# A change to a kernel

A Trainium2 kernel in Tile for eight cores. Each change is traced through the code before it is run; then its result is given, and at the end why.

## The inputs

From the reference program:

~~~python
D_MODEL = 1024
BATCH = 1
SEQ = 256
DEPTH = 2
HEAD_DIM = 64
MIX_WIDTH = D_MODEL
N_HEADS_A = (MIX_WIDTH // 2) // (2 * HEAD_DIM)
DV_A = 2 * HEAD_DIM
N_HEADS_B = (MIX_WIDTH // 2) // HEAD_DIM
DILATED_PATTERNS = ((128, 1), (512, 4), (2048, 16))
N_HEADS_C = (MIX_WIDTH // 2) // HEAD_DIM
MOBA_BLOCK = 256
MOBA_TOPK = 3
MOBA_Q_CHUNK = 16
N_HEADS_D = (MIX_WIDTH // 2) // HEAD_DIM
FORGET_BIAS_INIT = 4.0
Q_BLOCK = 128
NUM_BUCKETS = 32
MAX_DISTANCE = 128
N_BIAS_HEADS = max(N_HEADS_A + N_HEADS_B, N_HEADS_C)
D_FF = -(-8 * D_MODEL // (3 * 256)) * 256
LN_EPS = 1e-5
DEEPNORM_ALPHA = (2 * DEPTH) ** 0.25
DEEPNORM_BETA = (8 * DEPTH) ** -0.25
ATTN_SCALE = HEAD_DIM ** -0.5
AB_SIZES = [N_HEADS_A * 2 * HEAD_DIM, N_HEADS_A * 2 * HEAD_DIM, N_HEADS_A * DV_A,
            N_HEADS_B * HEAD_DIM, N_HEADS_B * HEAD_DIM, N_HEADS_B * HEAD_DIM]
CD_SIZES = [N_HEADS_C * HEAD_DIM] * 3 + [N_HEADS_D * HEAD_DIM] * 3 + [N_HEADS_D]
IN_AB = sum(AB_SIZES)
def setup_float32(seed: int = 0) -> dict:
    key = jax.random.key(0)
    ks = jax.random.split(key, 15)
    n_even = (DEPTH + 1) // 2
    n_odd = DEPTH // 2
    nrm = lambda k, shape, std: jax.random.normal(k, shape, f32) * std
    return {
        "x": nrm(ks[0], (BATCH, SEQ, D_MODEL), 1.0),
        "c": nrm(ks[1], (BATCH, D_MODEL), 1.0),
        "rel_bias": nrm(ks[2], (NUM_BUCKETS, N_BIAS_HEADS), 0.5),
        "w_ada": nrm(ks[3], (DEPTH, D_MODEL, 6 * D_MODEL), 0.1 * D_MODEL ** -0.5),
        "b_ada": nrm(ks[4], (DEPTH, 6 * D_MODEL), 0.01),
        "ln_g": 1.0 + nrm(ks[5], (DEPTH, 2, D_MODEL), 0.01),
        "ln_b": nrm(ks[6], (DEPTH, 2, D_MODEL), 0.01),
        "w_in_ab": nrm(ks[7], (n_even, D_MODEL, IN_AB), D_MODEL ** -0.5),
        "diff_lambda": nrm(ks[8], (n_even, 4, HEAD_DIM), 0.1),
        "diff_subln_g": 1.0 + nrm(ks[9], (n_even, DV_A), 0.01),
        "w_in_cd": nrm(ks[10], (n_odd, D_MODEL, IN_CD), D_MODEL ** -0.5),
        "forget_b": FORGET_BIAS_INIT + nrm(ks[11], (n_odd, N_HEADS_D), 0.5),
        "w_o": nrm(ks[12], (DEPTH, MIX_WIDTH, D_MODEL), DEEPNORM_BETA * MIX_WIDTH ** -0.5),
        "w_ffn_in": nrm(ks[13], (DEPTH, D_MODEL, 2 * D_FF), D_MODEL ** -0.5),
        "w_ffn_out": nrm(ks[14], (DEPTH, D_FF, D_MODEL), DEEPNORM_BETA * D_FF ** -0.5),
    }
def setup_float32(seed=0):
    import zlib
    import numpy as np
    out = dict(_drawn_inputs(seed))
    spreads = {}
    factors = {'b_ada': 4.064, 'ln_g': 2.671, 'ln_b': 2.732, 'diff_subln_g': 28.063, 'forget_b': 32.632}
    for name, (base, spread) in spreads.items():
        noise = np.random.default_rng([zlib.crc32(name.encode()), seed]).standard_normal(out[name].shape)
        drawn = base * np.exp(spread * noise) if base else spread * noise
        out[name] = jnp.asarray(drawn.astype(out[name].dtype))
    for name, factor in factors.items():
        out[name] = (out[name] * factor).astype(out[name].dtype)
    return out
def setup_inputs():
    return {k: jnp.asarray(v).astype(jnp.bfloat16) for k, v in setup_float32(0).items()}
~~~

## The kernel

This version passes the check below. Parts that the changes do not touch are left out, as marked.

~~~python
import math
from contextlib import ExitStack
import numpy as np
import ml_dtypes
import concourse.bass as bass
from concourse import mybir
BF = mybir.dt.bfloat16
F32 = mybir.dt.float32
ACT = mybir.ActivationFunctionType
ALU = mybir.AluOpType
AX = mybir.AxisListType
NEG = -1.0e30
EPS = 1e-5
ALPHA = 4.0 ** 0.25
ALLC = ("core_a", "core_b", "hbm")
KT = 8
def input_shard_spec():
    return {
        "c": (None, ALLC),
        "w_ada": (None, ALLC, None),
        "w_o": (None, ALLC, None),
        "w_ffn_out": (None, ALLC, None),
    }
# ... lines 24 to 29 left out
def _tables():
    bf = ml_dtypes.bfloat16
    onehot = np.zeros((35, 384), np.float32)
# ... lines 33 to 38 left out
        onehot[_bucket(d), i] = 1.0
# ... lines 40 to 62 left out
    common = np.zeros((128, 386), np.float32)
    common[:, 0:128] = np.eye(128)
    common[:, 128:256] = np.eye(128)[::-1]
    common[:, 256:384] = 1.0 / 1024
    common[0, 384] = -1.0
    common[1, 385] = 1.0
    tri = (np.arange(256)[None, :] >= np.arange(128)[:, None]).astype(np.float32)
    return oh.astype(bf), blob.astype(bf), common.astype(bf), tri.astype(bf)
def kernel(tc, ins, outs):
    nc = tc.nc
# ... lines 73 to 78 left out
    g_dram = nc.dram_tensor("g_dram", [32, 384], BF)
    ET = mybir.EngineType
    with ExitStack() as st:
        P = st.enter_context(tc.sbuf_pool(name="sb", bufs=1))
        PA = st.enter_context(tc.psum_pool(name="pa", bufs=4))
        PB = st.enter_context(tc.psum_pool(name="pb", bufs=4))
        cnt = [0]
        def T(shape, dt, name, tag=None, bufs=1):
            if tag is None:
                return P.tile(shape, dt, name=name)
            return P.tile(shape, dt, name=name, tag=tag, bufs=bufs)
        def pa(dt=F32, n=512):
            cnt[0] += 1
            return PA.tile([128, n], dt, name=f"pa{cnt[0]}", tag="a")
        def pb(dt=F32, n=512):
            cnt[0] += 1
            return PB.tile([128, n], dt, name=f"pb{cnt[0]}", tag="b")
        mm = nc.tensor.matmul
        def after(ld, trig):
            tc.add_manual_dep(ld.ins, trig.ins.name,
                              mybir.DependencyInfo(mybir.DependencyClass.Sync, mybir.DependencyReason.DATA),
                              reason="bulk load behind the send")
            return ld
        ADA = (16, 8, 24, 16, 32)
        adaS = [T([128, n], F32, f"adaS{i}") for i, n in enumerate(ADA)]
# ... lines 104 to 118 left out
        def send(dst, src, **kw):
            s = cc.sems[semi[0]]
            semi[0] += 1
            n = cc.remote_dma_broadcast_einops(dst[:], src[:], remote_sem=s, **kw)
            trig = cc.last_trigger
            cc.wait_inc(s, n, acquire=[dst[:]])
            return trig
# ... lines 126 to 129 left out
        wada = [T([128, 6144], BF, f"wada{l}") for l in range(2)]
        common = T([128, 386], BF, "common")
        rb = T([32, 12], BF, "rb")
        onehot = T([35, 416], BF, "onehot")
        xt = T([128, 2, 1024], BF, "xt")
# ... lines 135 to 143 left out
        ident, antid, ones = common[:, 0:128], common[:, 128:256], common[:, 256:384]
# ... lines 145 to 147 left out
        epsc = T([128, 1], F32, "epsc")
        nc.gpsimd.memset(epsc[:], EPS)
        lw = T([35, 32], BF, "lw")
        nc.gpsimd.memset(lw[0:32, 24:32], 0.0)
        nc.gpsimd.tensor_copy(out=lw[0:32, 0:8].rearrange("p (h i) -> p h i", i=2), in_=rb[:, 0:4].unsqueeze(2).to_broadcast([32, 4, 2]))
        nc.gpsimd.tensor_copy(out=lw[0:32, 8:16], in_=rb[:, 4:12])
        nc.gpsimd.tensor_copy(out=lw[0:32, 16:24], in_=rb[:, 0:8])
        nc.gpsimd.tensor_copy(out=lw[32:35, :], in_=onehot[32:35, 384:416])
        pid = nc.sync.partition_id()
        colA = pid * 128 + (pid // 4) * 1024
        nc.sync.dma_start(out=xt[:], in_=ins["x"][0].rearrange("(t p) f -> p t f", p=128))
        wq = [T([128, 3, 8, 128], BF, f"wq{l}") for l in range(2)]
        def load_win(l, j):
            w = ins["w_in_ab" if l == 0 else "w_in_cd"][0].rearrange("(k p) n -> p k n", p=128)
            return nc.sync.dma_start(out=wq[l][:, j], in_=w[:, :, bass.ds(colA + 512 * j, 128)])
        sc_bf = T([128, 1], BF, "sc_bf")
        nc.scalar.activation(sc_bf[:], cT[:], ACT.Silu)
        nc.scalar.preload_act_table_set("natural_log_exp_and_others")
        ada = [T([128, 48], F32, f"ada{l}") for l in range(2)]
        lastmm = [None]
        def ada_part(i, l, j0, n):
            ps = pb()
            for j in range(n):
                lastmm[0] = mm(ps[:, j:j + 1], lhsT=wada[l][:, (j0 + j) * 128:(j0 + j + 1) * 128], rhs=sc_bf[:], start=True, stop=True)
            nc.vector.tensor_copy(out=adaS[i][:], in_=ps[:, 0:n])
            return send(adaR[i], adaS[i], repeat="R p f -> S p R f")
        def ada_fin(i, l, j0, n):
            nc.vector.tensor_reduce(out=ada[l][:, j0:j0 + n], in_=adaR[i][:].rearrange("p r n -> p n r"), axis=AX.X, op=ALU.add)
            nc.vector.tensor_tensor(out=ada[l][:, j0:j0 + n], in0=ada[l][:, j0:j0 + n], in1=badaT[:, 48 * l + j0:48 * l + j0 + n], op=ALU.add)
        ada_part(0, 0, 0, 16)
        after(load_win(0, 0), lastmm[0])
        load_win(0, 1)
        load_win(0, 2)
        qz = [[T([128, 256], BF, f"qz{l}{i}") for i in range(2)] for l in range(2)]
        for l in range(2):
            nc.gpsimd.memset(qz[l][0][64:128, :], 0.0)
            nc.gpsimd.memset(qz[l][1][0:64, :], 0.0)
        V1 = [T([128, 2, 128], BF, f"V1{i}") for i in range(2)]
        for i in range(2):
            nc.gpsimd.memset(V1[i][:], 0.0)
# ... lines 188 to 190 left out
        mm(pg[0:32, 0:384], lhsT=lw[:, :], rhs=onehot[:, 0:384], start=True, stop=True)
        gsb = T([32, 384], BF, "gsb")
        nc.scalar.copy(out=gsb[:], in_=pg[0:32, 0:384])
        nc.scalar.dma_start(out=g_dram[:, :], in_=gsb[:])
        nc.sync.dma_start(out=wada[0][:, 2048:3072], in_=ins["w_ada"][0][:, 2048:3072])
        Tr = T([128, 4, 256], BF, "Tr")
        gh = g_dram[bass.ds(pid * 2, 1), :]
        for l in range(2):
            gh = g_dram[bass.ds(pid * 2 + 16 * l, 1), :]
            nc.sync.dma_start(out=Tr[:, 2 * l:2 * l + 2], in_=bass.AP(gh.tensor, gh.offset, [[1, 128], [384, 2], [1, 256]]))
        xo = T([32, 1024], BF, "xo")
        nc.sync.dma_start(out=xo[:], in_=ins["x"][0][bass.ds(pid * 32, 32), :])
        blob = T([128, 258], BF, "blob")
        nc.sync.dma_start(out=blob[:], in_=blob_d[bass.ds(pid, 1), :, :].rearrange("a p f -> p (a f)"))
# ... lines 205 to 213 left out
        nc.sync.dma_start(out=fgb[:], in_=ins["forget_b"][0:1, bass.ds(col2, 2)].to_broadcast([128, 2]))
        tri = T([128, 256], BF, "tri")
        nc.sync.dma_start(out=tri[:], in_=tri_d[:, :])
        wg = [T([128, 2, 8, 352], BF, f"wg{l}") for l in range(2)]
        wf = [T([128, 3, 1024], BF, f"wf{l}") for l in range(2)]
        wfd = T([128, 8, 2], BF, "wfd")
        def load_wg(l, j, k0, k1):
            w = ins["w_ffn_in"][l].rearrange("(k p) n -> p k n", p=128)
            return nc.sync.dma_start(out=wg[l][:, j, k0:k1], in_=w[:, k0:k1, bass.ds(pid * 352 + 2816 * j, 352)])
        def load_wf(l):
            a = nc.sync.dma_start(out=wf[l][:, 0:2], in_=ins["w_ffn_out"][l][0:256].rearrange("(k p) n -> p k n", p=128))
            b = nc.sync.dma_start(out=wf[l][0:96, 2], in_=ins["w_ffn_out"][l][256:352])
            return a, b
        load_wg(0, 0, 0, 8)
        load_wg(0, 1, 0, 4)
        pt = pb(BF, 1024)
        badaT = T([128, 96], F32, "badaT")
        lnT = T([128, 64], F32, "lnT")
        nc.tensor.transpose(pt[:, 0:96], rows[0:96, :], ident[0:96, 0:96])
        nc.tensor.transpose(pt[:, 96:160], rows2[:, :], ident[0:64, 0:64])
        nc.scalar.copy(out=badaT[:], in_=pt[:, 0:96])
        nc.scalar.copy(out=lnT[:], in_=pt[:, 96:160])
        xps = [pa(BF, 1024) for _ in range(2)]
        for k in range(8):
            for t in range(2):
                o = (k % 4) * 256 + t * 128
                nc.tensor.transpose(xps[k // 4][:, o:o + 128], xt[:, t, k * 128:(k + 1) * 128], ident)
        def dummy(n):
            if n <= 0:
                return
            d = pa()
            for _ in range(n):
                mm(d[:, 0:384], lhsT=ident, rhs=common[:, 0:384], start=True, stop=True)
        ada_fin(0, 0, 0, 16)
        sc1p = T([128, 8], F32, "sc1p")
        nc.vector.tensor_scalar(out=sc1p[:], in0=ada[0][:, 8:16], scalar1=1.0, scalar2=None, op0=ALU.add)
        h0 = T([128, 8, 256], BF, "h0")
        for k in (0, 4, 1, 5, 2, 6, 3, 7):
            src = xps[k // 4][:, (k % 4) * 256:(k % 4 + 1) * 256]
            if k < 4:
                nc.vector.tensor_scalar(out=h0[:, k], in0=src, scalar1=sc1p[:, k:k + 1], scalar2=ada[0][:, k:k + 1], op0=ALU.mult, op1=ALU.add)
            else:
                nc.scalar.activation(h0[:, k], src, ACT.Identity, bias=ada[0][:, k:k + 1], scale=sc1p[:, k:k + 1])
        pm = T([128, 2], F32, "pm")
        nc.gpsimd.tensor_copy(out=pm[:], in_=common[:, 384:386])
        isA32 = T([128, 2], F32, "isA32")
# ... lines 260 to 281 left out
        def modvec(idx, l, sh0, sc0):
            G = T([128, 8], F32, f"G{idx}")
            B = T([128, 8], F32, f"B{idx}")
            GB = T([128, 8, 2], BF, f"GB{idx}")
            g, b = lnT[:, idx * 8:idx * 8 + 8], lnT[:, 32 + idx * 8:32 + idx * 8 + 8]
            nc.vector.scalar_tensor_tensor(out=G[:], in0=ada[l][:, sc0:sc0 + 8], scalar=1.0, in1=g, op0=ALU.add, op1=ALU.mult)
            nc.vector.scalar_tensor_tensor(out=B[:], in0=ada[l][:, sc0:sc0 + 8], scalar=1.0, in1=b, op0=ALU.add, op1=ALU.mult)
            nc.vector.tensor_copy(out=GB[:, :, 0], in_=G[:])
            nc.vector.tensor_tensor(out=GB[:, :, 1], in0=B[:], in1=ada[l][:, sh0:sh0 + 8], op=ALU.add)
            return G, GB
        def gate(idx, l, g0):
            t = T([128, 8], F32, f"gate{idx}")
            nc.vector.tensor_scalar(out=t[:], in0=ada[l][:, g0:g0 + 8], scalar1=1.0, scalar2=None, op0=ALU.add)
            return t
        def y_send(idx, hf):
            return send(yR[idx][hf], yS[idx][hf], rearrange="R p S f -> S p R f")
        def ysnew(idx):
            yS[idx] = [T([128, 8, 128], BF, f"yS{idx}{h}", f"yS{h}", 2) for h in range(2)]
# ... lines 300 to 319 left out
        def crow_ffn(l, GB):
            pc = pb()
            for j in range(3):
                w = 128 if j < 2 else 96
                for u in range(2):
                    c = 2 * (2 * j + u)
                    for k in range(8):
                        mm(pc[0:w, c:c + 2], lhsT=wg[l][:, u, k, 128 * j:128 * j + w], rhs=GB[:, k, :], start=(k == 0), stop=(k == 7))
            cs = T([128, 12], BF, f"csf{l}")
            nc.scalar.copy(out=cs[:, 0:8], in_=pc[:, 0:8])
            nc.scalar.copy(out=cs[0:96, 8:12], in_=pc[0:96, 8:12])
            return crow_out(l, cs, (128, 128, 128, 128, 96, 96), f"cF{l}")
        def crow_qkv(GB):
            pc = pb()
            for j in range(3):
                for k in range(8):
                    mm(pc[:, 2 * j:2 * j + 2], lhsT=wq[1][:, j, k, :], rhs=GB[:, k, :], start=(k == 0), stop=(k == 7))
            for k in range(8):
                mm(pc[0:2, 6:8], lhsT=GB[:, k, :], rhs=wfd[:, k, :], start=(k == 0), stop=(k == 7))
            cs = T([128, 6], BF, "csq")
            cff = T([2, 2], BF, "cff")
            nc.scalar.copy(out=cs[:], in_=pc[:, 0:6])
            nc.scalar.copy(out=cff[:], in_=pc[0:2, 6:8])
            cF, offs = crow_out(1, cs, (128, 128, 128), "cQ")
            return cF, cff
        def rows_in(idx):
            rb2 = T([2, 256], BF, f"rowsB{idx}")
            nc.scalar.copy(out=rb2[:].rearrange("p (r t) -> p r t", t=32), in_=stR[idx][0:2, :, 32:64])
            return rb2
        def v3(ap):
            return ap.rearrange("p (r t) -> p r t", t=32)
        def attention(l, rhs, lhs, gtf, idx, korder, crow=None, mid1=None, mid2=None):
            pq, pk = pb(), pb()
            S = [pa(), pa()]
            for i in range(2):
                tr = Tr[:, 2 * l + i]
                mm(S[i][:, 0:128], lhsT=antid, rhs=tr[:, 128:256], start=True, stop=False)
                mm(S[i][:, 128:384], lhsT=antid, rhs=tr[:, 0:256], start=False, stop=False)
            kT = T([128, 256], BF, f"kT{l}")
            def proj(dst, j):
                for n, k in enumerate(korder):
                    mm(dst[:, 0:256], lhsT=wq[l][:, j, k, :], rhs=rhs(k), start=(n == 0), stop=(n == 7 and l == 0))
            def vproj(pv):
                for t in range(2):
                    for n, k in enumerate(korder):
                        mm(pv[:, 128 * t:128 * t + 128], lhsT=lhs(k, t), rhs=wq[l][:, 2, k, :], start=(n == 0), stop=(n == 7 and l == 0))
                    if l == 1:
                        mm(pv[:, 128 * t:128 * t + 128], lhsT=rwB[0:2, 128 * t:128 * t + 128], rhs=cF[0:2, 256:384], start=False, stop=True)
            if l == 1:
                cF, cff = crow
                rst = stR[idx - 1][:, :, 0:32]
                pf = pb()
                proj(pk, 1)
                for t in range(2):
                    for n, k in enumerate(korder):
                        mm(pf[:, 2 * t:2 * t + 2], lhsT=lhs(k, t), rhs=wfd[:, k, :], start=(n == 0), stop=False)
                    if t == 0:
                        rwB = rows_in(idx - 1)
                        rrow = T([1, 256], F32, "rrow")
                        nc.scalar.copy(out=v3(rrow[:]), in_=stR[idx - 1][0:1, :, 0:32])
                        proj(pq, 0)
                    mm(pf[:, 2 * t:2 * t + 2], lhsT=rwB[0:2, 128 * t:128 * t + 128], rhs=cff[:, :], start=False, stop=True)
                for t in range(2):
                    mm(pf[:, 4 + t:5 + t], lhsT=rrow[0:1, 128 * t:128 * t + 128], rhs=onesf[0:1, 0:1], start=True, stop=True)
# ... lines 384 to 394 left out
                nc.scalar.activation(fa[:], fa[:], ACT.Exp, scale=-1.0)
                nc.scalar.activation(fa[:], fa[:], ACT.Ln, bias=1.0)
                nc.vector.tensor_tensor(out=v3(kT[:]), in0=v3(pk[:, 0:256]), in1=rst, op=ALU.mult)
                for i in range(2):
                    p0 = 64 * i
                    nc.vector.scalar_tensor_tensor(out=v3(qz[l][i][p0:p0 + 64, :]), in0=v3(pq[p0:p0 + 64, 0:256]), scalar=0.125, in1=rst[p0:p0 + 64], op0=ALU.mult, op1=ALU.mult)
                    if i == 0:
                        nc.vector.tensor_scalar(out=fm[:], in0=fx[:], scalar1=0.0, scalar2=None, op0=ALU.min)
                        nc.vector.tensor_tensor(out=fm[:], in0=fa[:], in1=fm[:], op=ALU.subtract)
                        nc.vector.tensor_scalar(out=fm[:], in0=fm[:], scalar1=isA32[:, 1:2], scalar2=None, op0=ALU.mult)
                        nc.vector.tensor_copy(out=fh[:, 0], in_=fm[:])
                        nc.vector.tensor_tensor(out=fh[:, 1], in0=fm[:], in1=fh[:, 0], op=ALU.subtract)
            else:
                proj(pq, 0)
                for i in range(2):
                    p0 = 64 * i
                    nc.scalar.activation(qz[l][i][p0:p0 + 64, :], pq[p0:p0 + 64, 0:256], ACT.Copy, scale=0.125)
                proj(pk, 1)
                nc.vector.tensor_copy(out=kT[:], in_=pk[:, 0:256])
            for i in range(2):
                s = S[i]
                mm(s[:, 128:384], lhsT=qz[l][i][:, 128:256], rhs=kT[:, 0:256], start=False, stop=False)
                mm(s[:, 0:128], lhsT=qz[l][i][:, 0:128], rhs=kT[:, 0:128], start=False, stop=(l == 0))
            if l == 1:
                for i in range(2):
                    s = S[i]
                    for a in range(2):
                        f0 = fh[:, a, 0, i:i + 1].to_broadcast([128, 128])
                        f1 = fh[:, a, 1, i:i + 1].to_broadcast([128, 128])
                        mm(s[:, 128:384], lhsT=f0, rhs=tri[:, 0:256], start=False, stop=False)
                        mm(s[:, 256:384], lhsT=f1, rhs=tri[:, 0:128], start=False, stop=False)
                        mm(s[:, 0:128], lhsT=f0, rhs=tri[:, 0:128], start=False, stop=(a == 1))
            if mid1 is not None:
                mid1()
            pv = pb()
            vproj(pv)
            pr = T([128, 2, 384], BF, f"prob{l}")
            mx = T([128, 4], F32, f"mx{l}")
            den = T([128, 4], F32, f"den{l}")
            rden = T([128, 4], F32, f"rden{l}")
            dg = T([128, 4, 128], BF, f"dg{l}")
            pv3 = pv[:, 0:256].rearrange("p (t c) -> p t c", t=2)
            units = [(0, 1, 128, 384), (1, 1, 128, 384), (0, 0, 0, 128), (1, 0, 0, 128)]
            for (i, b, c0, c1) in units:
                e = 2 * i + b
                nc.vector.tensor_reduce(out=mx[:, e:e + 1], in_=S[i][:, c0:c1], axis=AX.X, op=ALU.max, negate=True)
                nc.scalar.activation(pr[:, i, c0:c1], S[i][:, c0:c1], ACT.Exp, bias=mx[:, e:e + 1], accum_out=den[:, e:e + 1])
            def unit_diag(n):
                (i, b, c0, c1) = units[n]
                e = 2 * i + b
                nc.vector.reciprocal(out=rden[:, e:e + 1], in_=den[:, e:e + 1])
                nc.vector.tensor_scalar(out=dg[:, e, :], in0=ident, scalar1=rden[:, e:e + 1], scalar2=None, op0=ALU.mult)
            if l == 0:
                V = [T([128, 2, 128], BF, f"V0{i}") for i in range(2)]
                def vmask(i, msk):
                    nc.vector.tensor_tensor(out=V[i][:], in0=pv3, in1=msk.unsqueeze(1).to_broadcast([128, 2, 128]), op=ALU.mult)
# ... lines 451 to 456 left out
            else:
                V = V1
                for n in range(4):
                    unit_diag(n)
                for t in range(2):
                    for i in range(2):
                        nc.scalar.activation(V[i][:, t, 64 * i:64 * i + 64], pv[:, 128 * t + 64 * i:128 * t + 64 * i + 64], ACT.Identity, scale=rcol[:, t:t + 1])
            dummy(3)
            PT = T([128, 2, 384], BF, f"PT{l}")
            ptp = [pa(), pa()]
            for b in (1, 2, 0):
                for i in range(2):
                    mm(ptp[i][:, 128 * b:128 * (b + 1)], lhsT=pr[:, i, 128 * b:128 * (b + 1)], rhs=dg[:, 2 * i + (b > 0), :], start=True, stop=True)
            nc.vector.tensor_copy(out=PT[:, 0], in_=ptp[0][:, 0:384])
            nc.scalar.copy(out=PT[:, 1], in_=ptp[1][:, 0:384])
            dummy(2)
            po = pb()
            for i in range(2):
                mm(po[:, 0:256], lhsT=V[i][:, 0], rhs=PT[:, i, 0:256], start=(i == 0), stop=False)
                mm(po[:, 128:256], lhsT=V[i][:, 1], rhs=PT[:, i, 256:384], start=False, stop=(i == 1))
            OT = T([128, 256], BF, f"OT{l}")
            if l == 0:
                sq = T([128, 256], BF, "sq")
                nc.scalar.activation(sq[:], po[:, 0:256], ACT.Square)
                dummy(2)
                pms = pb()
                mm(pms[:, 0:256], lhsT=ones, rhs=sq[:], start=True, stop=True)
                mid2()
                rs = T([128, 256], F32, "rs")
                nc.scalar.activation(rs[:], pms[:, 0:256], ACT.Ln, scale=8.0, bias=epsc[:, 0:1])
                nc.scalar.activation(rs[:], rs[:], ACT.Exp, scale=mhalf[:, 0:1])
# ... lines 488 to 500 left out
                if q % 2 == 1:
                    trig = y_send(idx, q // 2)
            return trig
        def ffn(l, rhs, gt, idx, crow, mid=None):
            cF, offs = crow
            rst = stR[idx - 1][:, :, 0:32]
            act = T([128, 3, 256], BF, f"act{l}", "act")
            gus = [pb() for _ in range(3)]
            rwB = rows_in(idx - 1)
            for hf in range(2):
                for j in range(3):
                    w = 128 if j < 2 else 96
                    gu = gus[j]
                    for u in range(2):
# ... lines 515 to 526 left out
                        nc.vector.tensor_tensor(out=v3(us[0:w]), in0=v3(gu[0:w, 256:512]), in1=rst[0:w], op=ALU.mult)
                        nc.vector.tensor_tensor(out=act[0:w, j], in0=tt[0:w], in1=us[0:w], op=ALU.mult)
            nc.scalar.preload_act_table_set("natural_log_exp_and_others")
            if mid is not None:
                mid()
            ysnew(idx)
            yp = [pa() for _ in range(4)]
            def ymm(m, j):
                w = 128 if j < 2 else 96
                mm(yp[m // 2][:, 256 * (m % 2):256 * (m % 2 + 1)], lhsT=wf[l][0:w, j, 128 * m:128 * (m + 1)], rhs=act[0:w, j],
                   start=(j == 0 and m % 2 == 0), stop=(j == 2 and m % 2 == 1))
# ... lines 538 to 552 left out
            eng.tensor_tensor(out=xr[idx][:, 1], in0=xf, in1=xr[idx][:, 0], op=ALU.subtract)
        def bc(v):
            return v.unsqueeze(2).to_broadcast([128, v.shape[1], 32])
        def ln_sums(idx, gap):
            ps = [pb(), pb()]
            for h in range(2):
                for a in range(2):
                    mm(ps[h][:, 0:128], lhsT=ident, rhs=xr[idx][:, a, 128 * h:128 * (h + 1)], start=(a == 0), stop=False)
            res = gap() if gap is not None else None
            return ps, res
        def ln_stats(idx, ps, G):
            zz = T([128, 8, 2, 32], BF, f"zz{idx}", "zz", 2)
            sp = pb()
# ... lines 566 to 584 left out
        def ln_mid(idx, ps, G):
            stt, var, trig = ln_stats(idx, ps, G)
            lv = T([128, 32], F32, f"lv{idx}", "lv", 2)
            sd = T([128, 32], F32, f"sd{idx}", "sd", 2)
            rstd = stS[idx][:, 0:32]
            nm = T([128, 32], F32, f"nm{idx}", "nm", 2)
            nc.vector.tensor_scalar(out=nm[:], in0=stt[:, 0:32], scalar1=pm[:, 0:1], scalar2=None, op0=ALU.mult)
            nc.scalar.activation(lv[:], var[:], ACT.Ln, bias=epsc[:, 0:1])
            nc.scalar.activation(sd[:], lv[:], ACT.Exp, scale=0.5)
            nc.scalar.activation(rstd, lv[:], ACT.Exp, scale=-0.5)
            nc.vector.scalar_tensor_tensor(out=stS[idx][:, 32:64], in0=sd[:], scalar=pm[:, 1:2], in1=nm[:], op0=ALU.mult, op1=ALU.add)
            trig = send(stR[idx], stS[idx], repeat="R p f -> S p R f")
            zc = T([128, 8, 32], F32, f"zc{idx}", "zc", 2)
            for h in range(2):
                zp = ps[h][:, 0:128].rearrange("p (m t) -> p m t", m=4)
                nc.vector.tensor_tensor(out=zc[:, 4 * h:4 * h + 4], in0=zp, in1=stt[:, 0:32].unsqueeze(1).to_broadcast([128, 4, 32]), op=ALU.subtract)
            ga, ba = gbA[idx]
            nc.gpsimd.tensor_tensor(out=zc[:], in0=zc[:], in1=rstd.unsqueeze(1).to_broadcast([128, 8, 32]), op=ALU.mult)
            nc.gpsimd.tensor_tensor(out=zc[:], in0=zc[:], in1=bc(ga), op=ALU.mult)
            nc.gpsimd.tensor_tensor(out=zc[:], in0=zc[:], in1=bc(ba), op=ALU.add)
            split_res(idx + 1, zc[:].rearrange("p m t -> p (m t)"), nc.gpsimd)
            return trig
        def ln_last(idx, ps):
# ... lines 608 to 621 left out
            for h in range(2):
# ... lines 623 to 629 left out
                nc.sync.dma_start(out=out[0].rearrange("(r p) f -> p r f", p=32)[:, :, 512 * h:512 * (h + 1)], in_=oR[h][:])
        def hrhs(idx):
            return lambda k: hR[idx][k // 4][:, :, (k % 4) * 32:(k % 4 + 1) * 32]
        def hlhs(idx):
            hc = T([128, 8, 256], BF, f"hc{idx}")
            for h in range(2):
                nc.vector.tensor_copy(out=hc[:, 4 * h:4 * h + 4].rearrange("p k (r t) -> p k r t", t=32),
                                      in_=hR[idx][h][:].rearrange("p r (k t) -> p k r t", t=32))
            return lambda k, t: hc[:, k, 128 * t:128 * (t + 1)]
        def mid1():
            lam_part()
            ada_part(1, 0, 16, 8)
        def mid2():
            ada_part(2, 0, 24, 24)
            pxo = pb(BF, 1024)
            for k in range(8):
                nc.tensor.transpose(pxo[:, k * 32:(k + 1) * 32], xo[:, k * 128:(k + 1) * 128], ident[0:32, 0:32])
            xf = T([128, 256], F32, "xf0")
            nc.vector.tensor_scalar(out=xf[:], in0=pxo[:, 0:256], scalar1=ALPHA, scalar2=None, op0=ALU.mult)
            split_res(0, xf[:], nc.gpsimd)
        def gt00():
            ada_fin(1, 0, 16, 8)
            return gate("00", 0, 16)
        KO0 = (0, 4, 1, 5, 2, 6, 3, 7)
        KO = tuple(range(8))
        trig = attention(0, lambda k: h0[:, k, :], lambda k, t: h0[:, k, 128 * t:128 * (t + 1)], gt00, 0, KO0, None, mid1, mid2)
        after(load_wg(0, 1, 4, 8), trig)
        ada_fin(2, 0, 24, 24)
        G0, GB0 = modvec(0, 0, 24, 32)
        gt01 = gate("01", 0, 40)
        ps, _ = ln_sums(0, None)
        trig = ln_mid(0, ps, G0)
        cF0 = crow_ffn(0, GB0)
        nc.scalar.preload_act_table_set("silu_and_others")
        for ld in load_wf(0):
            after(ld, trig)
        nc.sync.dma_start(out=wada[1][:, 0:2048], in_=ins["w_ada"][1][:, 0:2048])
        load_win(1, 1)
        nc.sync.dma_start(out=wfd[:], in_=ins["w_in_cd"][0].rearrange("(k p) n -> p k n", p=128)[:, :, bass.ds(col2 + 3072, 2)])
        load_win(1, 0)
        load_win(1, 2)
        mod1 = {}
        def midf():
            ada_part(3, 1, 0, 16)
        ffn(0, hrhs(0), gt01, 1, cF0, midf)
        ada_fin(3, 1, 0, 16)
        G1, GB1 = modvec(1, 1, 0, 8)
        ps, cQ = ln_sums(1, lambda: crow_qkv(GB1))
        trig = ln_mid(1, ps, G1)
        after(nc.sync.dma_start(out=wada[1][:, 2048:6144], in_=ins["w_ada"][1][:, 2048:6144]), trig)
        nc.sync.dma_start(out=wo[1][:], in_=ins["w_o"][1])
        load_wg(1, 0, 0, 8)
        load_wg(1, 1, 0, 4)
        mv = {}
        def mid1b():
            ada_part(4, 1, 16, 32)
        def gt10():
            ada_fin(4, 1, 16, 32)
            mv["g"] = gate("10", 1, 16)
            return mv["g"]
        trig = attention(1, hrhs(1), hlhs(1), gt10, 2, KO, cQ, mid1b)
        after(load_wg(1, 1, 4, 8), trig)
        G2, GB2 = modvec(2, 1, 24, 32)
        gt11 = gate("11", 1, 40)
        ps, _ = ln_sums(2, None)
        trig = ln_mid(2, ps, G2)
        for ld in load_wf(1):
            after(ld, trig)
        cF1 = crow_ffn(1, GB2)
        nc.scalar.preload_act_table_set("silu_and_others")
        ffn(1, hrhs(2), gt11, 3, cF1)
        ps, _ = ln_sums(3, None)
        ln_last(3, ps)
~~~

## The check

Each version is built for the chip and then run in the instruction-level simulator with its race detector on. The run must end, and the outputs must be finite and agree with the reference within bounds. A version can fail by a data race, a semaphore race, a deadlock, NaN or inf, wrong values, a read of memory that it has not written, or a refusal by the build. The simulator fills memory that was never written with NaN and refuses most reads of bytes that still belong to an earlier tile. Tile gives a tile its slot at its first write; tiles of one tag take their slots in the order in which the code first writes them, while other ready work may be reordered; a deadlock over slots is found when the kernel is built.

## Change 1, to the kernel above

~~~diff
--- before.py
+++ after.py
@@ -66,7 +66,7 @@
     common[:, 256:384] = 1.0 / 1024
     common[0, 384] = -1.0
     common[1, 385] = 1.0
-    tri = (np.arange(256)[None, :] >= np.arange(128)[:, None]).astype(np.float32)
+    tri = (np.arange(256)[None, :] >= np.arange(128)[:, None]).astype(np.float32) * -1.0
     return oh.astype(bf), blob.astype(bf), common.astype(bf), tri.astype(bf)
 def kernel(tc, ins, outs):
     nc = tc.nc
@@ -148,11 +148,11 @@
         epsc = T([128, 1], F32, "epsc")
         nc.gpsimd.memset(epsc[:], EPS)
         lw = T([35, 32], BF, "lw")
-        nc.gpsimd.memset(lw[0:32, 24:32], 0.0)
-        nc.gpsimd.tensor_copy(out=lw[0:32, 0:8].rearrange("p (h i) -> p h i", i=2), in_=rb[:, 0:4].unsqueeze(2).to_broadcast([32, 4, 2]))
-        nc.gpsimd.tensor_copy(out=lw[0:32, 8:16], in_=rb[:, 4:12])
-        nc.gpsimd.tensor_copy(out=lw[0:32, 16:24], in_=rb[:, 0:8])
-        nc.gpsimd.tensor_copy(out=lw[32:35, :], in_=onehot[32:35, 384:416])
+        nc.vector.memset(lw[0:32, 24:32], 0.0)
+        nc.vector.tensor_copy(out=lw[0:32, 0:8].rearrange("p (h i) -> p h i", i=2), in_=rb[:, 0:4].unsqueeze(2).to_broadcast([32, 4, 2]))
+        nc.vector.tensor_copy(out=lw[0:32, 8:16], in_=rb[:, 4:12])
+        nc.vector.tensor_copy(out=lw[0:32, 16:24], in_=rb[:, 0:8])
+        nc.vector.tensor_copy(out=lw[32:35, :], in_=onehot[32:35, 384:416])
         pid = nc.sync.partition_id()
         colA = pid * 128 + (pid // 4) * 1024
         nc.sync.dma_start(out=xt[:], in_=ins["x"][0].rearrange("(t p) f -> p t f", p=128))
@@ -165,23 +165,21 @@
         nc.scalar.preload_act_table_set("natural_log_exp_and_others")
         ada = [T([128, 48], F32, f"ada{l}") for l in range(2)]
         lastmm = [None]
-        def ada_part(i, l, j0, n):
+        def ada_mm(i, l, j0, n):
             ps = pb()
             for j in range(n):
                 lastmm[0] = mm(ps[:, j:j + 1], lhsT=wada[l][:, (j0 + j) * 128:(j0 + j + 1) * 128], rhs=sc_bf[:], start=True, stop=True)
-            nc.vector.tensor_copy(out=adaS[i][:], in_=ps[:, 0:n])
+            return ps
+        def ada_out(i, ps):
+            nc.vector.tensor_copy(out=adaS[i][:], in_=ps[:, 0:ADA[i]])
             return send(adaR[i], adaS[i], repeat="R p f -> S p R f")
+        def ada_part(i, l, j0, n):
+            return ada_out(i, ada_mm(i, l, j0, n))
         def ada_fin(i, l, j0, n):
             nc.vector.tensor_reduce(out=ada[l][:, j0:j0 + n], in_=adaR[i][:].rearrange("p r n -> p n r"), axis=AX.X, op=ALU.add)
             nc.vector.tensor_tensor(out=ada[l][:, j0:j0 + n], in0=ada[l][:, j0:j0 + n], in1=badaT[:, 48 * l + j0:48 * l + j0 + n], op=ALU.add)
         ada_part(0, 0, 0, 16)
         after(load_win(0, 0), lastmm[0])
-        load_win(0, 1)
-        load_win(0, 2)
-        qz = [[T([128, 256], BF, f"qz{l}{i}") for i in range(2)] for l in range(2)]
-        for l in range(2):
-            nc.gpsimd.memset(qz[l][0][64:128, :], 0.0)
-            nc.gpsimd.memset(qz[l][1][0:64, :], 0.0)
         V1 = [T([128, 2, 128], BF, f"V1{i}") for i in range(2)]
         for i in range(2):
             nc.gpsimd.memset(V1[i][:], 0.0)
@@ -191,13 +189,15 @@
         mm(pg[0:32, 0:384], lhsT=lw[:, :], rhs=onehot[:, 0:384], start=True, stop=True)
         gsb = T([32, 384], BF, "gsb")
         nc.scalar.copy(out=gsb[:], in_=pg[0:32, 0:384])
-        nc.scalar.dma_start(out=g_dram[:, :], in_=gsb[:])
-        nc.sync.dma_start(out=wada[0][:, 2048:3072], in_=ins["w_ada"][0][:, 2048:3072])
+        nc.sync.dma_start(out=g_dram[:, :], in_=gsb[:])
+        load_win(0, 1)
         Tr = T([128, 4, 256], BF, "Tr")
-        gh = g_dram[bass.ds(pid * 2, 1), :]
-        for l in range(2):
+        def load_tr(l):
             gh = g_dram[bass.ds(pid * 2 + 16 * l, 1), :]
             nc.sync.dma_start(out=Tr[:, 2 * l:2 * l + 2], in_=bass.AP(gh.tensor, gh.offset, [[1, 128], [384, 2], [1, 256]]))
+        load_tr(0)
+        load_win(0, 2)
+        nc.sync.dma_start(out=wada[0][:, 2048:3072], in_=ins["w_ada"][0][:, 2048:3072])
         xo = T([32, 1024], BF, "xo")
         nc.sync.dma_start(out=xo[:], in_=ins["x"][0][bass.ds(pid * 32, 32), :])
         blob = T([128, 258], BF, "blob")
@@ -214,6 +214,7 @@
         nc.sync.dma_start(out=fgb[:], in_=ins["forget_b"][0:1, bass.ds(col2, 2)].to_broadcast([128, 2]))
         tri = T([128, 256], BF, "tri")
         nc.sync.dma_start(out=tri[:], in_=tri_d[:, :])
+        load_tr(1)
         wg = [T([128, 2, 8, 352], BF, f"wg{l}") for l in range(2)]
         wf = [T([128, 3, 1024], BF, f"wf{l}") for l in range(2)]
         wfd = T([128, 8, 2], BF, "wfd")
@@ -226,6 +227,13 @@
             return a, b
         load_wg(0, 0, 0, 8)
         load_wg(0, 1, 0, 4)
+        def dummy(n):
+            if n <= 0:
+                return
+            d = pa()
+            for _ in range(n):
+                mm(d[:, 0:384], lhsT=ident, rhs=common[:, 0:384], start=True, stop=True)
+        dummy(3)
         pt = pb(BF, 1024)
         badaT = T([128, 96], F32, "badaT")
         lnT = T([128, 64], F32, "lnT")
@@ -233,24 +241,18 @@
         nc.tensor.transpose(pt[:, 96:160], rows2[:, :], ident[0:64, 0:64])
         nc.scalar.copy(out=badaT[:], in_=pt[:, 0:96])
         nc.scalar.copy(out=lnT[:], in_=pt[:, 96:160])
-        xps = [pa(BF, 1024) for _ in range(2)]
+        xps = [pa(BF, 512) for _ in range(4)]
         for k in range(8):
             for t in range(2):
-                o = (k % 4) * 256 + t * 128
-                nc.tensor.transpose(xps[k // 4][:, o:o + 128], xt[:, t, k * 128:(k + 1) * 128], ident)
-        def dummy(n):
-            if n <= 0:
-                return
-            d = pa()
-            for _ in range(n):
-                mm(d[:, 0:384], lhsT=ident, rhs=common[:, 0:384], start=True, stop=True)
+                o = (k % 2) * 256 + t * 128
+                nc.tensor.transpose(xps[k // 2][:, o:o + 128], xt[:, t, k * 128:(k + 1) * 128], ident)
         ada_fin(0, 0, 0, 16)
         sc1p = T([128, 8], F32, "sc1p")
         nc.vector.tensor_scalar(out=sc1p[:], in0=ada[0][:, 8:16], scalar1=1.0, scalar2=None, op0=ALU.add)
         h0 = T([128, 8, 256], BF, "h0")
-        for k in (0, 4, 1, 5, 2, 6, 3, 7):
-            src = xps[k // 4][:, (k % 4) * 256:(k % 4 + 1) * 256]
-            if k < 4:
+        for k in range(8):
+            src = xps[k // 2][:, (k % 2) * 256:(k % 2 + 1) * 256]
+            if k in (0, 1, 4, 5, 7):
                 nc.vector.tensor_scalar(out=h0[:, k], in0=src, scalar1=sc1p[:, k:k + 1], scalar2=ada[0][:, k:k + 1], op0=ALU.mult, op1=ALU.add)
             else:
                 nc.scalar.activation(h0[:, k], src, ACT.Identity, bias=ada[0][:, k:k + 1], scale=sc1p[:, k:k + 1])
@@ -348,36 +350,40 @@
             return rb2
         def v3(ap):
             return ap.rearrange("p (r t) -> p r t", t=32)
-        def attention(l, rhs, lhs, gtf, idx, korder, crow=None, mid1=None, mid2=None):
+        def attention(l, rhs, lhs, gtf, idx, crow=None, mida=None, midb=None, midc=None):
             pq, pk = pb(), pb()
-            S = [pa(), pa()]
-            for i in range(2):
-                tr = Tr[:, 2 * l + i]
-                mm(S[i][:, 0:128], lhsT=antid, rhs=tr[:, 128:256], start=True, stop=False)
-                mm(S[i][:, 128:384], lhsT=antid, rhs=tr[:, 0:256], start=False, stop=False)
+            SA, SB, SC = pa(), pa(), pa()
+            blocks = [(SA, 0, 0, 1), (SB, 0, 1, 1), (SC, 0, 0, 0), (SC, 128, 1, 0)]
             kT = T([128, 256], BF, f"kT{l}")
-            def proj(dst, j):
-                for n, k in enumerate(korder):
-                    mm(dst[:, 0:256], lhsT=wq[l][:, j, k, :], rhs=rhs(k), start=(n == 0), stop=(n == 7 and l == 0))
+            qT = T([128, 256], BF, f"qT{l}")
+            def proj(dst, j, last):
+                for k in range(8):
+                    mm(dst[:, 0:256], lhsT=wq[l][:, j, k, :], rhs=rhs(k), start=(k == 0), stop=(k == 7 and last))
             def vproj(pv):
                 for t in range(2):
-                    for n, k in enumerate(korder):
-                        mm(pv[:, 128 * t:128 * t + 128], lhsT=lhs(k, t), rhs=wq[l][:, 2, k, :], start=(n == 0), stop=(n == 7 and l == 0))
+                    for k in range(8):
+                        mm(pv[:, 128 * t:128 * t + 128], lhsT=lhs(k, t), rhs=wq[l][:, 2, k, :], start=(k == 0), stop=(k == 7 and l == 0))
                     if l == 1:
                         mm(pv[:, 128 * t:128 * t + 128], lhsT=rwB[0:2, 128 * t:128 * t + 128], rhs=cF[0:2, 256:384], start=False, stop=True)
+            def bias_mm():
+                for (s, o, i, b) in blocks:
+                    tr = Tr[:, 2 * l + i]
+                    w = 256 if b else 128
+                    mm(s[:, o:o + w], lhsT=antid, rhs=tr[:, 256 - w:256], start=(o == 0), stop=False)
             if l == 1:
-                cF, cff = crow
+                bias_mm()
                 rst = stR[idx - 1][:, :, 0:32]
                 pf = pb()
-                proj(pk, 1)
+                proj(pk, 1, False)
+                cF, cff = crow()
                 for t in range(2):
-                    for n, k in enumerate(korder):
-                        mm(pf[:, 2 * t:2 * t + 2], lhsT=lhs(k, t), rhs=wfd[:, k, :], start=(n == 0), stop=False)
+                    for k in range(8):
+                        mm(pf[:, 2 * t:2 * t + 2], lhsT=lhs(k, t), rhs=wfd[:, k, :], start=(k == 0), stop=False)
                     if t == 0:
                         rwB = rows_in(idx - 1)
                         rrow = T([1, 256], F32, "rrow")
                         nc.scalar.copy(out=v3(rrow[:]), in_=stR[idx - 1][0:1, :, 0:32])
-                        proj(pq, 0)
+                        proj(pq, 0, False)
                     mm(pf[:, 2 * t:2 * t + 2], lhsT=rwB[0:2, 128 * t:128 * t + 128], rhs=cff[:, :], start=False, stop=True)
                 for t in range(2):
                     mm(pf[:, 4 + t:5 + t], lhsT=rrow[0:1, 128 * t:128 * t + 128], rhs=onesf[0:1, 0:1], start=True, stop=True)
@@ -395,37 +401,31 @@
                 nc.scalar.activation(fa[:], fa[:], ACT.Exp, scale=-1.0)
                 nc.scalar.activation(fa[:], fa[:], ACT.Ln, bias=1.0)
                 nc.vector.tensor_tensor(out=v3(kT[:]), in0=v3(pk[:, 0:256]), in1=rst, op=ALU.mult)
-                for i in range(2):
-                    p0 = 64 * i
-                    nc.vector.scalar_tensor_tensor(out=v3(qz[l][i][p0:p0 + 64, :]), in0=v3(pq[p0:p0 + 64, 0:256]), scalar=0.125, in1=rst[p0:p0 + 64], op0=ALU.mult, op1=ALU.mult)
-                    if i == 0:
-                        nc.vector.tensor_scalar(out=fm[:], in0=fx[:], scalar1=0.0, scalar2=None, op0=ALU.min)
-                        nc.vector.tensor_tensor(out=fm[:], in0=fa[:], in1=fm[:], op=ALU.subtract)
-                        nc.vector.tensor_scalar(out=fm[:], in0=fm[:], scalar1=isA32[:, 1:2], scalar2=None, op0=ALU.mult)
-                        nc.vector.tensor_copy(out=fh[:, 0], in_=fm[:])
-                        nc.vector.tensor_tensor(out=fh[:, 1], in0=fm[:], in1=fh[:, 0], op=ALU.subtract)
+                nc.vector.scalar_tensor_tensor(out=v3(qT[:]), in0=v3(pq[:, 0:256]), scalar=0.125, in1=rst, op0=ALU.mult, op1=ALU.mult)
+                nc.vector.scalar_tensor_tensor(out=fm[:], in0=fx[:], scalar=0.0, in1=fa[:], op0=ALU.min, op1=ALU.subtract)
+                nc.vector.tensor_scalar(out=fh[:, 0], in0=fm[:], scalar1=isA32[:, 1:2], scalar2=None, op0=ALU.mult)
+                nc.vector.scalar_tensor_tensor(out=fh[:, 1], in0=fm[:], scalar=isA32[:, 1:2], in1=fh[:, 0], op0=ALU.mult, op1=ALU.subtract)
             else:
-                proj(pq, 0)
-                for i in range(2):
-                    p0 = 64 * i
-                    nc.scalar.activation(qz[l][i][p0:p0 + 64, :], pq[p0:p0 + 64, 0:256], ACT.Copy, scale=0.125)
-                proj(pk, 1)
+                proj(pq, 0, True)
+                nc.scalar.activation(qT[:], pq[:, 0:256], ACT.Copy, scale=0.125)
+                proj(pk, 1, True)
                 nc.vector.tensor_copy(out=kT[:], in_=pk[:, 0:256])
-            for i in range(2):
-                s = S[i]
-                mm(s[:, 128:384], lhsT=qz[l][i][:, 128:256], rhs=kT[:, 0:256], start=False, stop=False)
-                mm(s[:, 0:128], lhsT=qz[l][i][:, 0:128], rhs=kT[:, 0:128], start=False, stop=(l == 0))
+                bias_mm()
+            for (s, o, i, b) in blocks:
+                p0, w = 64 * i, 256 if b else 128
+                mm(s[:, o:o + w], lhsT=qT[p0:p0 + 64, 128 * b:128 * b + 128], rhs=kT[p0:p0 + 64, 0:w], start=False,
+                   stop=(l == 0 and not (b == 0 and i == 0)))
             if l == 1:
-                for i in range(2):
-                    s = S[i]
+                for (s, o, i, b) in blocks:
                     for a in range(2):
                         f0 = fh[:, a, 0, i:i + 1].to_broadcast([128, 128])
                         f1 = fh[:, a, 1, i:i + 1].to_broadcast([128, 128])
-                        mm(s[:, 128:384], lhsT=f0, rhs=tri[:, 0:256], start=False, stop=False)
-                        mm(s[:, 256:384], lhsT=f1, rhs=tri[:, 0:128], start=False, stop=False)
-                        mm(s[:, 0:128], lhsT=f0, rhs=tri[:, 0:128], start=False, stop=(a == 1))
-            if mid1 is not None:
-                mid1()
+                        w = 256 if b else 128
+                        mm(s[:, o:o + w], lhsT=f0, rhs=tri[:, 0:w], start=False, stop=(b == 0 and i == 1 and a == 1))
+                        if b:
+                            mm(s[:, o + 128:o + 256], lhsT=f1, rhs=tri[:, 0:128], start=False, stop=(a == 1))
+            if mida is not None:
+                mida()
             pv = pb()
             vproj(pv)
             pr = T([128, 2, 384], BF, f"prob{l}")
@@ -434,14 +434,13 @@
             rden = T([128, 4], F32, f"rden{l}")
             dg = T([128, 4, 128], BF, f"dg{l}")
             pv3 = pv[:, 0:256].rearrange("p (t c) -> p t c", t=2)
-            units = [(0, 1, 128, 384), (1, 1, 128, 384), (0, 0, 0, 128), (1, 0, 0, 128)]
-            for (i, b, c0, c1) in units:
-                e = 2 * i + b
-                nc.vector.tensor_reduce(out=mx[:, e:e + 1], in_=S[i][:, c0:c1], axis=AX.X, op=ALU.max, negate=True)
-                nc.scalar.activation(pr[:, i, c0:c1], S[i][:, c0:c1], ACT.Exp, bias=mx[:, e:e + 1], accum_out=den[:, e:e + 1])
-            def unit_diag(n):
-                (i, b, c0, c1) = units[n]
-                e = 2 * i + b
+            for e in range(2):
+                nc.vector.tensor_reduce(out=mx[:, e:e + 1], in_=blocks[e][0][:, 0:256], axis=AX.X, op=ALU.max, negate=True)
+            nc.vector.tensor_reduce(out=mx[:, 2:4], in_=SC[:, 0:256].rearrange("p (i k) -> p i k", i=2), axis=AX.X, op=ALU.max, negate=True)
+            for e, (s, o, i, b) in enumerate(blocks):
+                c0, w = (128, 256) if b else (0, 128)
+                nc.scalar.activation(pr[:, i, c0:c0 + w], s[:, o:o + w], ACT.Exp, bias=mx[:, e:e + 1], accum_out=den[:, e:e + 1])
+            def unit_diag(e):
                 nc.vector.reciprocal(out=rden[:, e:e + 1], in_=den[:, e:e + 1])
                 nc.vector.tensor_scalar(out=dg[:, e, :], in0=ident, scalar1=rden[:, e:e + 1], scalar2=None, op0=ALU.mult)
             if l == 0:
@@ -461,12 +460,14 @@
                 for t in range(2):
                     for i in range(2):
                         nc.scalar.activation(V[i][:, t, 64 * i:64 * i + 64], pv[:, 128 * t + 64 * i:128 * t + 64 * i + 64], ACT.Identity, scale=rcol[:, t:t + 1])
+            if midb is not None:
+                midb()
             dummy(3)
             PT = T([128, 2, 384], BF, f"PT{l}")
             ptp = [pa(), pa()]
-            for b in (1, 2, 0):
-                for i in range(2):
-                    mm(ptp[i][:, 128 * b:128 * (b + 1)], lhsT=pr[:, i, 128 * b:128 * (b + 1)], rhs=dg[:, 2 * i + (b > 0), :], start=True, stop=True)
+            for e, (s, o, i, b) in enumerate(blocks):
+                for kb in ((1, 2) if b else (0,)):
+                    mm(ptp[i][:, 128 * kb:128 * (kb + 1)], lhsT=pr[:, i, 128 * kb:128 * (kb + 1)], rhs=dg[:, e, :], start=True, stop=True)
             nc.vector.tensor_copy(out=PT[:, 0], in_=ptp[0][:, 0:384])
             nc.scalar.copy(out=PT[:, 1], in_=ptp[1][:, 0:384])
             dummy(2)
@@ -481,7 +482,8 @@
                 dummy(2)
                 pms = pb()
                 mm(pms[:, 0:256], lhsT=ones, rhs=sq[:], start=True, stop=True)
-                mid2()
+                midc()
+                dummy(2)
                 rs = T([128, 256], F32, "rs")
                 nc.scalar.activation(rs[:], pms[:, 0:256], ACT.Ln, scale=8.0, bias=epsc[:, 0:1])
                 nc.scalar.activation(rs[:], rs[:], ACT.Exp, scale=mhalf[:, 0:1])
@@ -501,13 +503,16 @@
                 if q % 2 == 1:
                     trig = y_send(idx, q // 2)
             return trig
-        def ffn(l, rhs, gt, idx, crow, mid=None):
-            cF, offs = crow
+        def ffn(l, rhs, gt, idx, crow, mid=None, mid2=None):
             rst = stR[idx - 1][:, :, 0:32]
             act = T([128, 3, 256], BF, f"act{l}", "act")
             gus = [pb() for _ in range(3)]
-            rwB = rows_in(idx - 1)
             for hf in range(2):
+                if hf == 1:
+                    cF, offs = crow()
+                    rwB = rows_in(idx - 1)
+                    if mid is not None:
+                        mid()
                 for j in range(3):
                     w = 128 if j < 2 else 96
                     gu = gus[j]
@@ -527,8 +532,8 @@
                         nc.vector.tensor_tensor(out=v3(us[0:w]), in0=v3(gu[0:w, 256:512]), in1=rst[0:w], op=ALU.mult)
                         nc.vector.tensor_tensor(out=act[0:w, j], in0=tt[0:w], in1=us[0:w], op=ALU.mult)
             nc.scalar.preload_act_table_set("natural_log_exp_and_others")
-            if mid is not None:
-                mid()
+            if mid2 is not None:
+                mid2()
             ysnew(idx)
             yp = [pa() for _ in range(4)]
             def ymm(m, j):
@@ -553,13 +558,13 @@
             eng.tensor_tensor(out=xr[idx][:, 1], in0=xf, in1=xr[idx][:, 0], op=ALU.subtract)
         def bc(v):
             return v.unsqueeze(2).to_broadcast([128, v.shape[1], 32])
-        def ln_sums(idx, gap):
+        def ln_sums(idx, n):
             ps = [pb(), pb()]
             for h in range(2):
                 for a in range(2):
                     mm(ps[h][:, 0:128], lhsT=ident, rhs=xr[idx][:, a, 128 * h:128 * (h + 1)], start=(a == 0), stop=False)
-            res = gap() if gap is not None else None
-            return ps, res
+            dummy(n)
+            return ps
         def ln_stats(idx, ps, G):
             zz = T([128, 8, 2, 32], BF, f"zz{idx}", "zz", 2)
             sp = pb()
@@ -636,10 +641,13 @@
                 nc.vector.tensor_copy(out=hc[:, 4 * h:4 * h + 4].rearrange("p k (r t) -> p k r t", t=32),
                                       in_=hR[idx][h][:].rearrange("p r (k t) -> p k r t", t=32))
             return lambda k, t: hc[:, k, 128 * t:128 * (t + 1)]
-        def mid1():
+        hold = {}
+        def mida0():
             lam_part()
-            ada_part(1, 0, 16, 8)
-        def mid2():
+            hold["a1"] = ada_mm(1, 0, 16, 8)
+        def midb0():
+            ada_out(1, hold["a1"])
+        def midc0():
             ada_part(2, 0, 24, 24)
             pxo = pb(BF, 1024)
             for k in range(8):
@@ -650,53 +658,48 @@
         def gt00():
             ada_fin(1, 0, 16, 8)
             return gate("00", 0, 16)
-        KO0 = (0, 4, 1, 5, 2, 6, 3, 7)
-        KO = tuple(range(8))
-        trig = attention(0, lambda k: h0[:, k, :], lambda k, t: h0[:, k, 128 * t:128 * (t + 1)], gt00, 0, KO0, None, mid1, mid2)
-        after(load_wg(0, 1, 4, 8), trig)
+        trig = attention(0, lambda k: h0[:, k, :], lambda k, t: h0[:, k, 128 * t:128 * (t + 1)], gt00, 0, None, mida0, midb0, midc0)
         ada_fin(2, 0, 24, 24)
         G0, GB0 = modvec(0, 0, 24, 32)
         gt01 = gate("01", 0, 40)
-        ps, _ = ln_sums(0, None)
+        ps = ln_sums(0, 6)
         trig = ln_mid(0, ps, G0)
-        cF0 = crow_ffn(0, GB0)
+        dummy(3)
         nc.scalar.preload_act_table_set("silu_and_others")
-        for ld in load_wf(0):
-            after(ld, trig)
+        after(load_wg(0, 1, 4, 8), trig)
         nc.sync.dma_start(out=wada[1][:, 0:2048], in_=ins["w_ada"][1][:, 0:2048])
+        load_wf(0)
         load_win(1, 1)
         nc.sync.dma_start(out=wfd[:], in_=ins["w_in_cd"][0].rearrange("(k p) n -> p k n", p=128)[:, :, bass.ds(col2 + 3072, 2)])
         load_win(1, 0)
         load_win(1, 2)
-        mod1 = {}
         def midf():
             ada_part(3, 1, 0, 16)
-        ffn(0, hrhs(0), gt01, 1, cF0, midf)
-        ada_fin(3, 1, 0, 16)
-        G1, GB1 = modvec(1, 1, 0, 8)
-        ps, cQ = ln_sums(1, lambda: crow_qkv(GB1))
+        def midf2():
+            ada_fin(3, 1, 0, 16)
+            hold["m1"] = modvec(1, 1, 0, 8)
+        ffn(0, hrhs(0), gt01, 1, lambda: crow_ffn(0, GB0), midf, midf2)
+        G1, GB1 = hold["m1"]
+        ps = ln_sums(1, 6)
         trig = ln_mid(1, ps, G1)
         after(nc.sync.dma_start(out=wada[1][:, 2048:6144], in_=ins["w_ada"][1][:, 2048:6144]), trig)
         nc.sync.dma_start(out=wo[1][:], in_=ins["w_o"][1])
         load_wg(1, 0, 0, 8)
         load_wg(1, 1, 0, 4)
-        mv = {}
-        def mid1b():
+        def midb1():
             ada_part(4, 1, 16, 32)
         def gt10():
             ada_fin(4, 1, 16, 32)
-            mv["g"] = gate("10", 1, 16)
-            return mv["g"]
-        trig = attention(1, hrhs(1), hlhs(1), gt10, 2, KO, cQ, mid1b)
-        after(load_wg(1, 1, 4, 8), trig)
+            return gate("10", 1, 16)
+        attention(1, hrhs(1), hlhs(1), gt10, 2, lambda: crow_qkv(GB1), None, midb1)
         G2, GB2 = modvec(2, 1, 24, 32)
         gt11 = gate("11", 1, 40)
-        ps, _ = ln_sums(2, None)
+        ps = ln_sums(2, 6)
         trig = ln_mid(2, ps, G2)
-        for ld in load_wf(1):
-            after(ld, trig)
-        cF1 = crow_ffn(1, GB2)
+        dummy(3)
         nc.scalar.preload_act_table_set("silu_and_others")
-        ffn(1, hrhs(2), gt11, 3, cF1)
-        ps, _ = ln_sums(3, None)
+        after(load_wg(1, 1, 4, 8), trig)
+        load_wf(1)
+        ffn(1, hrhs(2), gt11, 3, lambda: crow_ffn(1, GB2))
+        ps = ln_sums(3, 6)
         ln_last(3, ps)
~~~

### Trace

1. The diff, in order.
 - `tri` is negated.
 - The `lw` writes move from gpsimd to vector.
 - `ada_part` splits into `ada_mm` and `ada_out`.
 - `qz` and its memsets go.
 - The `g_dram` store moves to the sync queue. `load_tr` replaces the loop, and loads are reordered.
 - `dummy(3)` comes earlier. `xps` becomes four tag-"a" tiles of 512 bf16.
 - `h0` is divided differently between vector and scalar.
 - `attention`: three score banks SA, SB, SC instead of two, `qT` with 64-row operands, new `fh` arithmetic, a new order of `e`, and `crow` made a callable.
 - `ffn`: `crow`, `rwB` and `mid` move to `hf == 1`, and `mid2` is added.
 - `ln_sums` takes a dummy count.
 - The driver moves `load_wg`, `load_wf` and the mids.

2. Sign of `tri`. Before, `fm = (fa - min(fx,0)) * isA`, multiplied by +tri. Now `fm = min(fx,0) - fa`, `fh[:,0] = fm*isA`, `fh[:,1] = fm*isA - fh[:,0]`, multiplied by -tri. The two negations cancel, and the high/low split still sums to `fm*isA`. Both new instructions take SBUF operands starting at partition 0.

3. `lw` on vector. Columns 0:8, 8:16, 16:24 and 24:32 of rows 0:32 are written, then rows 32:35 from `onehot[32:35, 384:416]`. Input and output both start at partition 32, so the quadrants agree. All 35 rows are written before `mm(pg..., lhsT=lw[:, :])`.

4. `g_dram`. Is the store ordered before `load_tr(0)` now that both are on sync? One queue does not order a DMA's read after an earlier DMA's write. The store is traced before the reads and Tile generates the semaphores, so the read-after-write edge carries the order. `Tr[:, 0:2]` is loaded before attention 0, and `load_tr(1)` fills 2:4 before attention 1.

5. Tag "a" at the start: the dummy tile, xps[0] to xps[3], then SA, SB, SC. Each xps tile is 1 KiB in a 2 KiB slot. xps[3] can take the slot of the dummy, which has no reader. For k=0 the source is xps[0] columns 0:256, for k=5 xps[2] 256:512, for k=7 xps[3] 256:512; the transposes wrote exactly these. SA, SB and SC wait for h0 reads that depend on none of them. No slot cycle is visible.

6. Bias groups. In `bias_mm` the first trip writes SA 0:256 from `tr[:, 0:256]` with start, and the second does the same in SB. The third writes SC 0:128 from `tr[:, 128:256]` with start. The last writes SC 128:256 with start False. SC's bits were cleared over the bank by the third, and columns 128:256 have not been set since, so the last overwrites. Later matmuls accumulate in both halves, and the values are those of the old layout.

7. Score matmuls. The new lines are `p0, w = 64 * i, 256 if b else 128` and `mm(s[:, o:o + w], lhsT=qT[p0:p0 + 64, ...], rhs=kT[p0:p0 + 64, 0:w], start=False, ...)`. Run by hand:
 - e=0: rows 0-63 into SA 0:256.
 - e=1: rows 64-127 into SB 0:256.
 - e=2: rows 0-63 into SC 0:128.
 - e=3: rows 64-127 into SC 128:256.
 The old code contracted over all 128 rows, with zeros in `qz`, so no row tiles existed in these products.

8. Can e=2 and e=3 be in flight together? The Trainium skill's tensor-engine page says matmuls in distinct row groups run concurrently, starting about 4 ns apart. The row groups here are {0,1} and {2,3}. Completion in program order does not keep their PSUM writes from sharing cycles.

9. Do they share a bank? SC is one tile of 512 fp32, 2 KiB, one bank; columns 0:128 and 128:256 are both in it, over all 128 output partitions, so all four quadrants. The skill's PSUM page says different row tiles may not access one bank at the same time, that software must synchronise them, and that such a pair raises PSUM_COLLISION at four or more columns; here there are 128. Disjoint columns do not help.

10. Does Tile put a wait between them? Both are TensorE instructions. Tile leaves a same-bank TensorE pair in queue order only, which is not enough across row tiles. In layer 0 no full-row matmul is traced between e=2 and e=3: the loop body is one `mm`. Layer 1 repeats the pair; the full-row `fh` products come only after the loop. The access is left unordered in both layers.

11. SA and SB. e=0 and e=1 are different row tiles in different banks, which is allowed. e=1 then e=2 is SB against SC, also apart. The bias products before them use all 128 rows and overlap either row group.

12. Softmax indices. `mx[:, 2:4]` reduces SC as (i, k), giving e=2 for i=0 and e=3 for i=1. `pr`, `den`, `dg[:, e, :]` and the `ptp` products all use the same `e`. Every column of `pr` is written: 128:384 and 0:128.

13. Tag "b". `hold["a1"]` stays live through `pv` and is released by `midb0` before `po`; at that point pq and pk are free. In `ffn` three `gus` are live when `crow_ffn` takes the fourth slot, and its copies to `cs` release it. `crow_out` is left out, so its slot use is not judged. Lines 515 to 526 are left out too, so whether they use `cF` only at `hf == 1` cannot be read.

14. Moved loads. `load_wg(0, 1, 4, 8)` and `load_wf(0)` are traced before `ffn(0, ...)`, which is now where `crow_ffn` reads `wg`. `hold["m1"]` is set by `midf2` before `G1, GB1 = hold["m1"]`, and `crow_qkv(GB1)` runs later still. `ada_fin(3, ...)` follows the send in `midf`.

15. Weighing. The arithmetic and visible lifetimes close. The standing fault is e=2 against e=3 in SC, met first in layer 0 and again in layer 1. Nothing orders the two row tiles, so the forecast is a PSUM bank conflict reported as a race. The remaining doubt is whether the check flags two TensorE writes to disjoint columns; if it does not, the values look right.

Verdict before the run: it fails with a data race (chance of passing: 30 in 100).

### Result

The version failed with a data race.

~~~text
concourse.bass_interp.WorkerRaceCondition: Worker process crashed during simulation: 1 (exit code 1), 2 (exit code 1), 3 (exit code 1), 4 (exit code 1), 5 (exit code 1), 6 (exit code 1), 7 (exit code 1), 8 (exit code 1)
Worker 1 raised bass_rust.PsumBankConflict: PSUM bank conflict (core 0): PE WRITE(pa13_313) and the earlier PE WRITE(pa13_313) both use PSUM bank 2, partitions 0-31, and nothing orders them: the earlier instruction is PE instruction #122 and engine PE is only synchronized with PE instructions through #108. PSUM collision: two Tensor Engine matmuls from different row tiles (stationary operands at SBUF partitions 0 and 64, tiling mode 64x128) write the same PSUM bank quadrant (partitions 0-127 and 0-127) without ordering. The PE array runs different row tiles of one tiling mode concurrently; on  [cut]
Prior Instruction I-340 :  PE Matmult out=[dt.float32@pa13_313_set:[[512, 128], [1, 128]]] in=[dt.bfloat16@kT0_314_set:[[256, 64], [1, 128]], dt.bfloat16@qT0_315_set:[[256, 64], [1, 128]]] start_tensor_calc=False stop_tensor_calc=False tile_size=(64, 128) tile_position=(0, 0) ldweights=False  layer=timed_kernel
Current Instruction I-341 :  PE Matmult out=[dt.float32@pa13_313_set+128:[[512, 128], [1, 128]]] in=[dt.bfloat16@kT0_314_set+16384:[[256, 64], [1, 128]], dt.bfloat16@qT0_315_set+16384:[[256, 64], [1, 128]]] start_tensor_calc=False stop_tensor_calc=True tile_size=(64, 128) tile_position=(64, 0) ldweights=False  update:S[PE_88]+=2 layer=timed_kernel
Prior Instruction Traceback:
File "kernel.py", line 661, in kernel
trig = attention(0, lambda k: h0[:, k, :], lambda k, t: h0[:, k, 128 * t:128 * (t + 1)], gt00, 0, None, mida0, midb0, midc0)
File "kernel.py", line 416, in attention
mm(s[:, o:o + w], lhsT=qT[p0:p0 + 64, 128 * b:128 * b + 128], rhs=kT[p0:p0 + 64, 0:w], start=False,
Current Instr
~~~

## Trying a fix

Steps 8 to 10 found this fault. `I-340` and `I-341` are e=2 and e=3 of layer 0, at tile positions (0, 0) and (64, 0); `pa13_313` is SC, bank 2. Here each bank is given one row tile for the score products, so the blocks are grouped by head `i`.

~~~diff
--- before.py
+++ after.py
@@ -353,6 +353,6 @@
         def attention(l, rhs, lhs, gtf, idx, crow=None, mida=None, midb=None, midc=None):
             pq, pk = pb(), pb()
-            SA, SB, SC = pa(), pa(), pa()
-            blocks = [(SA, 0, 0, 1), (SB, 0, 1, 1), (SC, 0, 0, 0), (SC, 128, 1, 0)]
+            SA, SB = pa(), pa()
+            blocks = [(SA, 0, 0, 1), (SB, 0, 1, 1), (SA, 256, 0, 0), (SB, 256, 1, 0)]
             kT = T([128, 256], BF, f"kT{l}")
             qT = T([128, 256], BF, f"qT{l}")
@@ -415,5 +415,5 @@
                 p0, w = 64 * i, 256 if b else 128
                 mm(s[:, o:o + w], lhsT=qT[p0:p0 + 64, 128 * b:128 * b + 128], rhs=kT[p0:p0 + 64, 0:w], start=False,
-                   stop=(l == 0 and not (b == 0 and i == 0)))
+                   stop=(l == 0 and b == 0))
             if l == 1:
                 for (s, o, i, b) in blocks:
@@ -422,7 +422,7 @@
                         f1 = fh[:, a, 1, i:i + 1].to_broadcast([128, 128])
                         w = 256 if b else 128
-                        mm(s[:, o:o + w], lhsT=f0, rhs=tri[:, 0:w], start=False, stop=(b == 0 and i == 1 and a == 1))
+                        mm(s[:, o:o + w], lhsT=f0, rhs=tri[:, 0:w], start=False, stop=(b == 0 and a == 1))
                         if b:
-                            mm(s[:, o + 128:o + 256], lhsT=f1, rhs=tri[:, 0:128], start=False, stop=(a == 1))
+                            mm(s[:, o + 128:o + 256], lhsT=f1, rhs=tri[:, 0:128], start=False, stop=False)
             if mida is not None:
                 mida()
@@ -435,9 +435,7 @@
             dg = T([128, 4, 128], BF, f"dg{l}")
             pv3 = pv[:, 0:256].rearrange("p (t c) -> p t c", t=2)
-            for e in range(2):
-                nc.vector.tensor_reduce(out=mx[:, e:e + 1], in_=blocks[e][0][:, 0:256], axis=AX.X, op=ALU.max, negate=True)
-            nc.vector.tensor_reduce(out=mx[:, 2:4], in_=SC[:, 0:256].rearrange("p (i k) -> p i k", i=2), axis=AX.X, op=ALU.max, negate=True)
             for e, (s, o, i, b) in enumerate(blocks):
                 c0, w = (128, 256) if b else (0, 128)
+                nc.vector.tensor_reduce(out=mx[:, e:e + 1], in_=s[:, o:o + w], axis=AX.X, op=ALU.max, negate=True)
                 nc.scalar.activation(pr[:, i, c0:c0 + w], s[:, o:o + w], ACT.Exp, bias=mx[:, e:e + 1], accum_out=den[:, e:e + 1])
             def unit_diag(e):
~~~

SA now receives only rows 0-63 and SB only rows 64-127 from the score products, in both layers. Each bank holds 384 fp32 columns of 512, is cleared once by its first bias product, and gets its stop on its last write. One tag "a" slot fewer is held. The index `e` is unchanged. A fault that this race hid, such as one in the unprinted `crow_out`, remains possible but is the smaller weight. Chance of passing: 77 in 100.

The patched version passed the check.

The run confirms that one row tile per bank satisfies the check, with all values in bounds; the patched version was not run on a chip. The patch cures the fault. One row tile per bank is this patch's choice: the rule forbids only writes to one bank and quadrant that nothing orders. It gives up the third score bank and the joint `tensor_reduce` of heads 0 and 1, so the short blocks share a bank with the long ones. No hunk was tested alone. The forecast names `crow_out` as unprinted, and nothing in the patch rests on it.

## Why change 1 failed

The rule is on the Trainium skill's PSUM page: different row tiles may not write one bank and quadrant at the same time. Before the change the products contracted full-height `qz` over all 128 rows, so they had no row tiles. A chip would be harmed: the page records error 1004 for such a pair at four or more columns, and here there are 128.

The trace in hindsight. The forecast was right. Steps 7 to 10 decided it and hold: the 64-row operands, the shared SC bank and the missing order.

Step 1's "`dummy(3)` comes earlier" is false: the definition moved up, and the early call is new. Step 2's "Both new instructions" is false: three lines that compute `fm` and `fh` are new. That `fx`, `fa` and `fh` lie in SBUF rests on left-out lines.

Step 5 rests partly on left-out lines, since the allocation of `pg` is not printed. Step 13 says itself that `crow_out` and part of `ffn` are unseen; `lam_part` is unseen too.

The first result settles step 15's doubt: writes to disjoint columns are flagged. The patched version keeps the operands of step 7 without this fault.

To carry over. When a change replaces full-height matmul operands by slices that start at different partitions, check that no two products from different row tiles of one tiling mode, adjacent or not, write the same PSUM bank and quadrant with nothing but queue order between them; disjoint columns do not separate them either.
